# A change to a kernel

A Trainium2 kernel in raw Bass. Each change is traced through the code before it is run; then its result is given, and at the end why.

## The inputs

From the reference program:

~~~python
D_MODEL = 1024
BATCH = 1
SEQ = 256
DEPTH = 2
GRID_W = 64
CTX_LEN = 256
N_MIXERS = 2
EXPAND = 2
E_HY = EXPAND * D_MODEL
FILTER_EMB = 33
FILTER_WIDTH = 64
DECAY_TARGET = 1e-2
FAST_DECAY_PCT = 0.3
SLOW_DECAY_PCT = 1.5
MAX_DECAY = math.log(DECAY_TARGET) / FAST_DECAY_PCT
MIN_DECAY = math.log(DECAY_TARGET) / SLOW_DECAY_PCT
HEAD_DIM = 128
N_HEADS = (EXPAND * D_MODEL) // HEAD_DIM
N_KV = N_HEADS // 4
GROUP = N_HEADS // N_KV
QD = N_HEADS * HEAD_DIM
KVD = N_KV * HEAD_DIM
ROPE_AXIS_DIM = HEAD_DIM // 2
ROPE_THETA = 10000.0
Q_BLOCK = 128
EPS = 1e-6
W_LRU = D_MODEL // 2
LRU_BLOCKS = 8
LRU_C = 8.0
CONV_K = 4
SSM_HEAD_DIM = 64
SSM_D_INNER = D_MODEL
SSM_HEADS = SSM_D_INNER // SSM_HEAD_DIM
SSM_GROUPS = 2
SSM_STATE = 128
SSM_CHUNK = 128
SSM_CONV_CH = SSM_D_INNER + 2 * SSM_GROUPS * SSM_STATE
ATTN_HEAD_DIM = 64
ATTN_Q_HEADS = (D_MODEL // 2) // ATTN_HEAD_DIM
ATTN_KV_HEADS = 2
WINDOW = 128
ATTN_BLOCK = WINDOW
IN_COLS = sum(_SEG)
PEER_HEADS = 8
def setup_inputs(seed=0):
    out = dict(first_inputs(seed))
    for name, value in second_inputs(seed + 1).items():
        if name != "x":
            out[name + "_2"] = value
    return out
def setup_inputs(seed=0):
    import zlib
    import numpy as np
    out = dict(_drawn_inputs(seed))
    spreads = {}
    factors = {'hy_conv_b': 3.066,
     'hy_fb1': 6.618,
     'hy_fb2': 5.535,
     'hy_fb3': 4.985,
     'hy_freq': 4.307,
     'at_q_g': 7.492,
     'at_k_g': 8.0,
     'rg_conv_b_2': 3.534,
     'rg_ba_2': 64.0,
     'rg_bx_2': 47.316,
     'ssm_conv_b_2': 4.157,
     'ssm_d_2': 6.722,
     'ssm_norm_g_2': 5.216,
     'attn_sinks_2': 8.0}
    for name, (base, spread) in spreads.items():
        noise = np.random.default_rng([zlib.crc32(name.encode()), seed]).standard_normal(out[name].shape)
        drawn = base * np.exp(spread * noise) if base else spread * noise
        out[name] = __import__('jax').numpy.asarray(drawn.astype(out[name].dtype))
    for name, factor in factors.items():
        out[name] = (out[name] * factor).astype(out[name].dtype)
    return out
~~~

## The kernel

This version passes the check below. Parts that the changes do not touch are left out, as marked.

~~~python
from contextlib import ExitStack
import numpy as np
import concourse.bass as bass
from concourse import mybir
ALU = mybir.AluOpType
ACT = mybir.ActivationFunctionType
AX_X = mybir.AxisListType.X
F32 = mybir.dt.float32
F32R = mybir.dt.float32r
U32 = mybir.dt.uint32
P = 128
D = 1024
T = 256
T2 = 2 * T
KT = D // P
DEPTH = 2
CHUNK = 2048
UNITS = 4
UNIT = CHUNK // UNITS
RING = 4
E_HY = 2 * D
ADA_EARLY, ADA_LATE = 8, 16
CT = E_HY // P
HEADS, KV_HEADS = 16, 4
LRU_T, XBC_T, Z_T, Q_T = 4, 12, 8, 4
SSM_HEADS, SSM_GROUPS = 16, 2
PEER_HEADS, NKEYS, TOPK = 8, 128, 16
# ... lines 28 to 33 stand in the diff
HYC = [("re", 2 * T), ("im", 2 * T), ("sn", 2 * T), ("rex", 2 * P), ("ire", 2 * T), ("iim", 2 * T),
       ("z", T)]
ROPE = [("cos", T), ("sin", T), ("rot", P)]
VEC1 = [("c", 16), ("norm_g", 16), ("ada_b", 48), ("conv_w", 144), ("conv_b", 48), ("hy_d", 16), ("q_g", 1),
        ("k_g", 1), ("fb", 3), ("freq", 1), ("emb_g", 8), ("emb_b", 8), ("fw", 192)]
LAYER = [("rg_w", 16), ("rg_b", 4), ("ba", 4), ("bx", 4), ("lam", 4), ("ssm_w", 48), ("ssm_b", 12),
         ("dt_bias", 1), ("a_log", 1), ("ssm_d", 8), ("ssm_g", 8), ("ln1_g", 8), ("ln1_b", 8), ("ln2_g", 8),
         ("ln2_b", 8), ("sinks", 8)]
WIDE = [("w_dt", 128), ("keys", 256), ("rg_wax", 1024), ("amask", 2 * T)]
def columns(table):
    at, out = 0, {}
    for name, n in table:
        out[name] = (at, n)
        at += n
    return out, at
class Uses:
    def __init__(self, n):
        self.n, self.base = n, 0
    def at(self, off, i=0, per=0):
        k = self.base + off
        return k % self.n, (k // self.n + i * (per // self.n) if per else k // self.n)
def program(nc, A, out):
    ctx = ExitStack()
    with ctx:
# ... lines 58 to 63 left out
        def table(name, layout):
            at, n = columns(layout)
            t = sb(name, [P, n])
            return t, {k: t[:, a:a + m] for k, (a, m) in at.items()}
        wring = sb("wring", [P, RING, CHUNK])
        const_t, C = table("const_t", CONST)
        wide_t, WD = table("wide_t", WIDE)
        lay_t, LV = [], []
        for l in range(DEPTH):
            t, v = table(f"lay{l}_t", LAYER)
            lay_t.append(t)
            LV.append(v)
# ... lines 76 to 83 left out
        def arena_r(name, at, words):
            return nc.alloc_sbuf_tensor_at(name, [P, words], F32R, offset=base + 4 * (RES + at))
        vec_t = arena[:, ARENA - VEC:]
        V1 = {k: vec_t[:, a:a + m] for k, (a, m) in columns(VEC1)[0].items()}
        class Carve:
            def __init__(self, at=0, mem=arena):
                self.at, self.mem = at, mem
            def take(self, *shape):
                n = int(np.prod(shape))
                ap = self.mem[:, self.at:self.at + n]
                self.at += n
                assert self.at <= ARENA, self.at
                if len(shape) == 2:
                    ap = ap.rearrange("p (a b) -> p a b", a=shape[0])
                if len(shape) == 3:
                    ap = ap.rearrange("p (a b c) -> p a b c", a=shape[0], b=shape[1])
                if len(shape) == 4:
                    ap = ap.rearrange("p (a b c d) -> p a b c d", a=shape[0], b=shape[1], c=shape[2])
                return ap
        def view(ap, a):
            return ap.rearrange("p (a b) -> p a b", a=a)
        bank = [ctx.enter_context(nc.psum_tensor(f"bank{b}", [P, 512], F32)) for b in range(8)]
        H1_R = view(arena_r("h1_r", 0, 2 * KT * T2)[:, :], 2 * KT)
        H1_HI, H1_LO = H1_R[:, 0:KT, :], H1_R[:, KT:, :]
        c1 = Carve(2 * KT * T2)
        YG_AT = c1.at
        YG = c1.take(CT, T2)
        YG_HI = H1_R
        YG_LO = view(arena_r("yg_r", YG_AT, CT * T2)[:, :], CT)
# ... lines 113 to 122 left out
        PR4_AT = c1.at
# ... lines 124 to 130 left out
        end1 = c1.at
        ADAROW = arena[:, YG_AT:YG_AT + ADA_EARLY * 256].rearrange("p (n c) -> p n c", n=ADA_EARLY)
        HF = Carve(YG_AT + 2 * 3072).take(4, T)
        keep = BLOCKS * T + 2 * UNITS * UNIT
# ... lines 135 to 137 left out
        assert keep + 5 * P <= ARENA - VEC
# ... lines 139 to 142 left out
        TM1 = Carve(PR4_AT).take(KT, T2)
        assert PR4_AT + KT * T2 <= BLOCKS * T
        c2 = Carve(2 * KT * T2)
# ... lines 146 to 162 left out
        assert max(c2.at, end1) <= BLOCKS * T, (c2.at, end1)
        OG = arena[:, 0:HEADS * T].rearrange("p (h t) -> p h t", h=HEADS)
        og_r = H1_R.rearrange("p a t -> p (a t)")
        OG_LO, OG_HI = view(og_r[:, 0:HEADS * T], HEADS), view(og_r[:, HEADS * T:2 * HEADS * T], HEADS)
        c3 = Carve()
# ... lines 168 to 170 left out
        PRJ_AT = c3.at
        PRJ = c3.take(34, T)
        MIX_AT = c3.at
        MIX = c3.take(16, T)
        RG_AT = c3.at
# ... lines 176 to 190 left out
        end3 = c3.at
        MIX_LO = view(arena_r("mix_lo", MIX_AT, 16 * T)[:, :], 16)
        MIX_HI = view(arena_r("mix_hi", PRJ_AT, 16 * T)[:, :], 16)
# ... lines 194 to 201 left out
        G = arena[:, 0:BLOCKS * T].rearrange("p (j t) -> p j t", j=BLOCKS)
        c5 = Carve(0, arena_r("peer_r", BLOCKS * T, 2 * UNITS * UNIT + 4 * T))
        SPLIT = c5.take(UNITS, 2, UNIT)
        GPR = c5.take(2, 2, T)
        GA = Carve(BLOCKS * T + c5.at).take(T)
        c5 = Carve(BLOCKS * T)
        OHA = c5.take(8, P)
        OHB = c5.take(8, P)
        PAIR = c5.take(3, T)
        assert end3 <= BLOCKS * T
# ... lines 212 to 220 stand in the diff
        NR = 2 * PEER_HEADS
        BV = c6.take(NR, TOPK)
# ... lines 223 to 232 stand in the diff
        h_hi = view(res_r[:, KT * T:], KT)
        h_lo1 = view(arena_r("h_lo1", MIX_AT + 8 * T, KT * T)[:, :], KT)
        h_lo2 = view(res_r[:, 0:KT * T], KT)
        vec_in = sem("vec_in")
        tables_in = sem("tables_in")
        x_in = sem("x_in")
        late_landed = sem("late_landed")
        late_done = sem("late_done")
        late_used = sem("late_used")
        lru_done = sem("lru_done")
        w_landed = sems("w_landed", RING)
        chunk_done = sems("chunk_done", RING)
        split_hi = sem("split_hi")
        split_lo = sem("split_lo")
        unit_used = sem("unit_used")
# ... lines 248 to 250 left out
        bank_free = sems("bank_free", 2)
# ... lines 252 to 266 left out
        W = Uses(RING)
        B = [Uses(1), Uses(1)]
        stored = sem("stored")
        def wide(ap, axis, n):
            shape = list(ap.shape)
            shape.insert(axis, n)
            return ap.unsqueeze(axis).to_broadcast(shape)
        def col(ap, c):
            return ap.unsqueeze(2)[:, c, :]
# ... lines 276 to 287 stand in the diff
            full, rest = divmod(n, RING)
            if full > 1:
                with e.Fori(0, full) as i:
                    for j in range(RING):
                        yield i, j
            else:
                for j in range(full * RING):
                    yield 0, j
            for j in range(rest):
                yield full, j
        def slot_of(name, i, j):
            k = first[name] + j
            return k % RING, k // RING + i
        def bank_of(name, i, j):
            b = (first[name] + j) % 2
            return b, uses[name][b] + j // 2 + (RING // 2) * i
        def wait_chunk(pe, name, i, j):
            s, r = slot_of(name, i, j)
            pe.wait_ge(w_landed[s], 16 * (r + 1))
            return wring[:, s, :]
        def wait_done(e, name, i, j):
            s, r = slot_of(name, i, j)
            e.wait_ge(chunk_done[s], r + 2)
        def stream_chunk(sp, name, src, i, j, idx):
            s, r = slot_of(name, i, j)
            sp.wait_ge(chunk_done[s], r + 1)
            sp.dma_start(wring[:, s, :], src[idx]).then_inc(w_landed[s], 16)
# ... lines 315 to 321 stand in the diff
            at += n * UNITS
        def unit_of(name, i, q):
            return split_first[name] + UNITS * RING * i + q
        def raw_quarter(name, i, j, q):
            return wring[:, slot_of(name, i, j)[0], q * UNIT:(q + 1) * UNIT]
        def hi_quarter(act, name, i, j, q, n, buf):
            s, r = slot_of(name, i, j)
            act.wait_ge(w_landed[s], 16 * (r + 1))
            act.wait_ge(unit_used, n + 1)
            act.activation(SPLIT[:, buf, 0, :], raw_quarter(name, i, j, q), ACT.Copy).then_inc(split_hi, 1)
        def lo_quarter(v, name, i, j, q, n, buf, last):
            v.wait_ge(split_hi, n + 1)
            v.tensor_tensor(SPLIT[:, buf, 1, :], raw_quarter(name, i, j, q), SPLIT[:, buf, 0, :].bitcast(F32),
                            ALU.subtract).then_inc(split_lo, 1)
            if last:
                v.drain().then_inc(chunk_done[slot_of(name, i, j)[0]], 1)
        def split_activations(v, src, hi, lo):
            n = src.shape[1] // 2
            for k in range(2):
                v.tensor_copy(hi[:, k * n:(k + 1) * n, :], src[:, k * n:(k + 1) * n, :])
            v.drain()
            for k in range(2):
                v.tensor_tensor(lo[:, k * n:(k + 1) * n, :], src[:, k * n:(k + 1) * n, :],
                                hi[:, k * n:(k + 1) * n, :].bitcast(F32), ALU.subtract)
        def mm3(pe, out_ap, w_hi, w_lo, x_hi, x_lo, start, stop, **kw):
            pe.matmul(out_ap, w_hi, x_hi, start=start, stop=False, **kw)
            pe.matmul(out_ap, w_hi, x_lo, start=False, stop=False, **kw)
            return pe.matmul(out_ap, w_lo, x_hi, start=False, stop=stop, **kw)
        piece = lambda ap, q: ap[:, 4 * q:4 * q + 4, :]
        def parts_scalar(act, src, hi):
            for q in range(UNITS):
                act.activation(piece(hi, q), piece(src, q), ACT.Copy).then_inc(part_hi, 1)
        def parts_vector(v, src, hi, lo, base):
            for q in range(UNITS):
                v.wait_ge(part_hi, base + q + 1)
                v.tensor_tensor(piece(lo, q), piece(src, q), piece(hi, q).bitcast(F32), ALU.subtract).then_inc(part_lo, 1)
        def product3(pe, name, n, x_hi, x_lo, width, kt, parts=None):
            for i, j in turns(pe, n):
                b, u = bank_of(name, i, j)
                pe.wait_ge(bank_free[b], u + 1)
                for q in range(UNITS):
                    c = unit_of(name, i, UNITS * j + q)
                    pe.wait_ge(split_lo, c + 1)
                    if parts is not None:
                        pe.wait_ge(part_lo, parts + q + 1)
                    for m in range(UNIT // P):
                        t, k = divmod(q * (UNIT // P) + m, kt)
                        w = slice(m * P, (m + 1) * P)
                        mm = mm3(pe, bank[b][:, t * width:(t + 1) * width], SPLIT[:, q, 0, w], SPLIT[:, q, 1, w],
                                 x_hi[:, k, :], x_lo[:, k, :], k == 0, k == kt - 1)
                    mm.then_inc(unit_used, 1)
        def ahead(e, n, work, drain, started=False):
            full, rest = divmod(n, RING)
            if not started:
                work(0, 0)
            if full > 1:
                with e.Fori(0, full - 1) as i:
                    for j in range(RING):
# ... lines 380 to 382 left out
            for j in range(n - RING * lead):
                if RING * lead + j + 1 < n:
                    work(lead, j + 1)
                drain(lead, j)
        def hi_chunk(act, name):
            def work(i, j):
                for q in range(UNITS):
                    hi_quarter(act, name, i, j, q, unit_of(name, i, UNITS * j + q), q)
            return work
        def hi_rest(act, name):
            work = hi_chunk(act, name)
            for j in range(1, 8):
                work(0, j)
        def lo_chunk(v, name):
            def work(i, j):
                for q in range(UNITS):
                    lo_quarter(v, name, i, j, q, unit_of(name, i, UNITS * j + q), q, q == UNITS - 1)
            return work
        def wait_product(e, name, i, j):
            e.wait_ge(unit_used, unit_of(name, i, UNITS * j + UNITS - 1) + 1 + UNITS)
# ... lines 403 to 406 left out
        def ada_rows_of(pe, ap, w):
            for k in range(KT):
                q = slice(32 * (k % 4), 32 * (k % 4) + 32)
# ... lines 410 to 415 left out
        def ada_tensor(pe):
# ... lines 417 to 421 left out
            for j in range(ADA_EARLY):
                w = wait_chunk(pe, "ada", j // RING, j % RING)
                b, u = bank_of("ada", j // RING, j % RING)
                pe.wait_ge(bank_free[b], u + 1)
# ... lines 426 to 436 left out
        def ada_vector(v):
            for j in range(ADA_EARLY):
                b, _ = bank_of("ada", j // RING, j % RING)
                wait_done(v, "ada", j // RING, j % RING)
                v.tensor_copy(ADAROW[:, j, :], bank[b][:, 0:256]).then_inc(bank_free[b], 1)
# ... lines 442 to 458 left out
        def rms_scalar(act, l):
# ... lines 460 to 465 left out
            act.activation(H1_HI[:, :, T:T2], TM1[:, :, T:T2], ACT.Copy).then_inc(h_ready, 1)
# ... lines 467 to 476 left out
        def rms_vector(v, l):
# ... lines 478 to 486 left out
            v.tensor_tensor(H1_LO[:, :, T:T2], TM1[:, :, T:T2], H1_HI[:, :, T:T2].bitcast(F32),
                            ALU.subtract).then_inc(h_ready, 1)
# ... lines 489 to 552 left out
        def hyena_sync(sp, w_src, dec_src, w4_src):
            with sp.Fori(0, CT // 2) as i:
                for j in range(2):
                    sp.wait_ge(kb_ready, 2 * i + j + 1)
                    sp.dma_start(DEC[:, j, 0:512], dec_src[2 * i + j]).then_inc(dec_landed[j], 16)
                    sp.dma_start(DEC[0:64, j, 512:], w4_src[2 * i + j]).then_inc(dec_landed[j], 16)
                    for q in range(2):
                        stream_chunk(sp, "hy_in", w_src, i, 2 * j + q, i * RING + 2 * j + q)
        def tile_product3(pe, name, i, j, t, width):
            pe.wait_ge(bank_free[t], uses[name][t] + j + RING * i + 1)
            for q in (2 * t, 2 * t + 1):
                pe.wait_ge(split_lo, unit_of(name, i, UNITS * j + q) + 1)
# ... lines 565 to 569 left out
                mm.then_inc(unit_used, 1)
        def wait_tile(e, name, i, j, t):
            e.wait_ge(unit_used, unit_of(name, i, UNITS * j + 2 * t + 1) + 1 + UNITS)
# ... lines 573 to 636 left out
        def hyena_scalar(act):
# ... lines 638 to 643 left out
            with act.Fori(0, CT // 2) as i:
                for j in range(2):
# ... lines 646 to 653 left out
                    act.activation(KNORM[:, 0:1], bank[4][:, 2 * P:2 * P + 1], ACT.Copy).then_inc(kspec_ready, 1)
                    hi(i, 2 * j + 1, 1)
                    act.wait_ge(late_done, c + 2)
                    act.activation(LROW, bank[2][:, 0:256], ACT.Copy).then_inc(ada_rows, 1)
                    act.wait_ge(t_done, c + 1)
                    act.activation(UT, bank[5][:, :], ACT.Copy).then_inc(ut_ready, 1)
# ... lines 660 to 662 left out
                    act.activation(ZS1, bank[1][:, :], ACT.Silu).then_inc(bank_free[1], 1)
                    act.drain().then_inc(zs_ready, 1)
                    hi(i, 2 * j + 2, 1)
        def two(ap):
            return ap.rearrange("p (s t) -> p s t", s=2)
        def hyena_vector(v):
# ... lines 669 to 688 left out
            def head(i, j):
# ... lines 690 to 696 left out
                v.tensor_tensor(view(KSD[:, 1, :], 2), kb[:, :, 0, :], kb[:, :, 1, :],
                                ALU.subtract).then_inc(ksd_ready, 1)
                wait_tile(v, "hy_in", i, 2 * j, 0)
                conv(c, 0, bank[0][:, :]).then_inc(bank_free[0], 1)
                lo(i, 2 * j + 1, 0)
                wait_tile(v, "hy_in", i, 2 * j, 1)
                conv(c, 1, bank[1][:, :]).then_inc(bank_free[1], 1)
                v.drain()
                v.tensor_tensor(U, CX[:, 0, :], CX[:, 1, :], ALU.mult).then_inc(u_ready, 1)
            def tail(i, j):
# ... lines 707 to 709 left out
                conv(c, 2, bank[0][:, :]).then_inc(bank_free[0], 1)
# ... lines 711 to 746 left out
        def add_gated(v, name, l, seqs):
            def add(i, j):
                n = i * RING + j
                b, _ = bank_of(name, i, j)
# ... lines 751 to 755 left out
                a.then_inc(bank_free[b], 1)
# ... lines 757 to 783 left out
        def kv_scalar(act):
            def drain_head(i, g):
                wait_tile(act, "kv", i, g, 0)
                act.activation(KR[:, g, :], bank[0][:, :], ACT.Copy).then_inc(bank_free[0], 1)
                wait_tile(act, "kv", i, g, 1)
                act.activation(VR[:, g, :], bank[1][:, :], ACT.Copy).then_inc(bank_free[1], 1)
            ahead(act, KV_HEADS, hi_chunk(act, "kv"), drain_head)
# ... lines 791 to 794 left out
        def gather(act, name, dst, func, n, started=False):
            def drain_bank(i, j):
                b, _ = bank_of(name, i, j)
                wait_product(act, name, i, j)
                act.activation(dst[:, i * RING + j, :], bank[b][:, :], func).then_inc(bank_free[b], 1)
            ahead(act, n, hi_chunk(act, name), drain_bank, started)
        pairs = lambda ap: ap.rearrange("p (n a) t -> p n (a t)", a=2)
# ... lines 802 to 816 left out
        def prep_scalar(act):
# ... lines 818 to 820 left out
            for g in range(KV_HEADS):
                act.wait_ge(vt_done, g + 1)
                act.activation(VR[:, g, :], bank[6 + g % 2][:, :], ACT.Copy).then_inc(v_ready, 1)
# ... lines 824 to 887 left out
        def heads_scalar(act):
# ... lines 889 to 898 left out
            def pair(g, pp, more):
# ... lines 900 to 906 left out
                if pp == 0:
                    act.wait_ge(og_done, 2 * n + 2)
                    act.activation(VS, view2(VR[:, g, :], 4), ACT.Copy).then_inc(vs_ready, 1)
                if more:
                    root(n + 1)
                for q in range(4):
                    act.wait_ge(pt_done, 4 * n + q + 1)
                    act.activation(PTV[:, q // 2, :, (q % 2) * P:(q % 2 + 1) * P], view2(bank[4 + q][:, :], 4),
                                   ACT.Copy).then_inc(pt_ready, 1)
# ... lines 916 to 918 left out
        def heads_vector(v):
# ... lines 920 to 922 left out
            def normed(n):
# ... lines 924 to 926 left out
                v.scalar_tensor_tensor(QN, pairs(QR)[:, n, :], V1["q_g"], RSA, ALU.mult, ALU.mult).then_inc(qn_ready, 1)
# ... lines 928 to 972 left out
        def norm_scalar(act, q, centred):
            act.wait_ge(ln_sum, q + 1)
            act.activation(MU, bank[2][:, 0:T], ACT.Copy, scale=1.0 / D).then_inc(ln_mu, 1)
# ... lines 976 to 979 left out
        def norm_vector(v, q, src, centred, g, b, dst, parts):
            v.drain().then_inc(ln_in, 1)
            v.wait_ge(ln_mu, q + 1)
            v.tensor_tensor(centred, src, wide(MU, 1, KT), ALU.subtract).then_inc(ln_xc, 1)
            v.wait_ge(ln_sd, q + 1)
            v.reciprocal(RS, RS)
            v.drain()
            v.tensor_tensor(centred, centred, wide(RS, 1, KT), ALU.mult)
            v.drain()
            for k in range(KT):
                v.tensor_scalar(dst[:, k, :], centred[:, k, :], g[:, k:k + 1], b[:, k:k + 1], ALU.mult, ALU.add)
            v.drain()
            if parts:
                split_activations(v, dst, *parts)
            v.drain().then_inc(h_new, 1)
# ... lines 995 to 1038 left out
        def proj_scalar(act, l):
            name = f"proj{l}"
            def drain_bank(i, j):
                b, _ = bank_of(name, i, j)
                wait_product(act, name, i, j)
                act.activation(PRJ2[:, i * RING + j, :], bank[b][:, :], ACT.Copy).then_inc(bank_free[b], 1)
            ahead(act, 17, hi_chunk(act, name), drain_bank)
# ... lines 1046 to 1048 left out
            act.activation(SROW[0:16, 3, 0:1], LV[l]["a_log"][0:16, :], ACT.Exp).then_inc(alog_out, 1)
# ... lines 1050 to 1113 left out
        def lru_vector(v, l):
# ... lines 1115 to 1121 left out
            for t in range(4):
                work(2, t)
                b, u = bank_of(name, 0, t // 2)
                v.wait_ge(bank_free[b], u + 2)
# ... lines 1126 to 1181 left out
        def ssm_tensor(pe, l):
            pe.wait_ge(cols_ready, l + 1)
            with pe.Fori(0, SSM_GROUPS) as g:
# ... lines 1185 to 1201 left out
                def output(t):
                    m = 4 * n + t
                    par = t % 2
# ... lines 1205 to 1229 left out
        def ssm_scalar(act, l):
            with act.Fori(0, SSM_GROUPS) as g:
# ... lines 1232 to 1235 left out
                for t in range(-1, 4):
                    if t < 3:
                        m, par = 4 * n + t + 1, (t + 1) % 2
                        act.wait_ge(x_conv, m + 1)
                        act.activation(XS[:, par, :], CV, ACT.Silu).then_inc(x_ready, 1)
# ... lines 1241 to 1245 left out
                        act.activation(ST0, bank[6][:, 0:P], ACT.Copy).then_inc(st_ready, 1)
# ... lines 1247 to 1252 left out
        def ssm_vector(v, l):
# ... lines 1254 to 1260 left out
            with v.Fori(0, SSM_GROUPS) as g:
# ... lines 1262 to 1269 left out
                def decayed(t):
                    par = t % 2
# ... lines 1272 to 1274 left out
                    v.tensor_tensor(EX1[:, par], EX1[:, par], wide(BC[:, 1, P:2 * P], 1, 2), ALU.mult).then_inc(m_ready, 1)
                def inputs(t):
                    m, par, tile = 4 * n + t, t % 2, 4 * g + t
# ... lines 1278 to 1311 left out
        def window_tensor(pe, l):
# ... lines 1313 to 1316 left out
            def scores(m0):
                m, par = 4 * l + m0, m0 % 2
# ... lines 1319 to 1328 left out
            for m0 in range(4):
                m, par = 4 * l + m0, m0 % 2
                if m0 < 3:
                    scores(m0 + 1)
                for hh in range(2):
                    pe.wait_ge(sw_p, 2 * m + hh + 1)
                    for k, src in enumerate((0, T, T + P)):
                        mm = pe.transpose(bank[6 + hh][:, k * P:(k + 1) * P], SM[par][:, hh, src:src + P], ident)
# ... lines 1337 to 1339 left out
                for hh in range(2):
                    q = slice(hh * 64, hh * 64 + 64)
# ... lines 1342 to 1346 left out
        def window_scalar(act, l):
            act.wait_ge(lru_done, l + 1)
            act.wait_ge(vtk_mm, l + 1)
            act.activation(VTK, view(bank[2][:, 0:2 * P], 2), ACT.Copy).then_inc(vtk_ready, 1)
            act.activation(QS[:, 0, :], PRJ[:, Q0, :], ACT.Copy).then_inc(qs_ready, 1)
            for m0 in range(4):
                m, par = 4 * l + m0, m0 % 2
                if m0 < 3:
                    act.activation(QS[:, 1 - par, :], PRJ[:, Q0 + m0 + 1, :], ACT.Copy).then_inc(qs_ready, 1)
                sm, st = SM[par], ST[par]
# ... lines 1357 to 1362 left out
                for hh in range(2):
                    act.wait_ge(sw_t, 2 * m + hh + 1)
                    act.activation(PT3[:, hh, :], bank[6 + hh][:, 0:3 * P], ACT.Copy).then_inc(sw_tc, 1)
        def window_vector(v, l):
            sinks = LV[l]["sinks"].rearrange("p (m h) -> p m h", h=2)
            v.drain().then_inc(lru_done, 1)
            def maxima(m0):
                sm, st = SM[m0 % 2], ST[m0 % 2]
                for hh in range(2):
                    c = slice(2 * hh, 2 * hh + 2)
                    v.wait_ge(sw_done, 2 * (4 * l + m0) + hh + 1)
                    v.scalar_tensor_tensor(sm[:, hh, :], bank[4 + hh][:, :], HALF_SCALE, WD["amask"], ALU.mult, ALU.add)
                    v.drain()
                    v.reduce_max(st[:, 0, c], view(sm[:, hh, :], 2), AX_X)
                    v.drain()
                    v.tensor_scalar(st[:, 1, c], st[:, 0, c], sinks[:, m0, hh:hh + 1], -1.0, ALU.max, ALU.mult)
                    v.drain()
                    v.tensor_scalar(st[:, 3, c], st[:, 1, c], sinks[:, m0, hh:hh + 1], None, ALU.add).then_inc(sw_max, 1)
            maxima(0)
            for m0 in range(4):
                m, sm, st = 4 * l + m0, SM[m0 % 2], ST[m0 % 2]
                for hh in range(2):
                    c = slice(2 * hh, 2 * hh + 2)
# ... lines 1386 to 1390 left out
                    v.tensor_tensor(view(sm[:, hh, :], 2), view(sm[:, hh, :], 2), wide(st[:, 4, c], 2, T),
                                    ALU.mult).then_inc(sw_p, 1)
                if m0 < 3:
                    maxima(m0 + 1)
                v.wait_ge(sw_pv, m + 1)
                v.tensor_copy(MIX[:, 12 + m0, :], bank[3][:, 0:T]).then_inc(sw_out, 1)
            v.drain().then_inc(mix_ready, 1)
        def residual_vector(v, l):
            def add(i, j):
                n = i * RING + j
                b, _ = bank_of(f"out{l}", i, j)
                wait_product(v, f"out{l}", i, j)
                v.scalar_tensor_tensor(tmp[:, n, :], h[:, n, :], ALPHA, bank[b][:, 0:T], ALU.mult,
                                       ALU.add).then_inc(bank_free[b], 1)
# ... lines 1405 to 1409 left out
        g_done = sem("g_done")
        g_in = sem("g_in")
        acc_zero = sem("acc_zero")
        u_done = sem("u_done")
        gp_ready = sem("gp_ready")
        G4 = G.rearrange("p j (n t) -> p n t j", t=4)
        GROUPS = T // 4
        def peer_units(e, name, unit, begin=None, middle=None):
            def step(i, j, more):
                n = UNITS * j + 2
                if more:
                    unit(i, j + 1, 0, unit_of(name, i, n), 2)
                if middle:
                    middle(i, j)
                if more:
                    unit(i, j + 1, 1, unit_of(name, i, n + 1), 3)
                    n += 2
                unit(i, j, 2, unit_of(name, i, n), n % UNITS)
                unit(i, j, 3, unit_of(name, i, n + 1), (n + 1) % UNITS)
            for q in range(2):
# ... lines 1430 to 1440 stand in the diff
            pe.wait_ge(q8_ready, l + 1)
            for f in range(8):
                tt, hp = f // 4, f % 4
                if f >= 4:
                    pe.wait_ge(sc_in, 8 * l + f - 3)
                for a in range(2):
# ... lines 1447 to 1452 stand in the diff
                    mm = pe.transpose(bank[2 + tt][:, q * P:(q + 1) * P], IJG[:, q, tt * P:(tt + 1) * P], ident)
                mm.then_inc(ijt_done, 1)
            with pe.Fori(0, GROUPS // 2) as i:
                for half in range(2):
                    x = GROUPS * l + 2 * i + half
                    pe.wait_ge(hot, x + 1)
                    pe.wait_ge(g_in, x + 1)
                    for s in range(4):
                        mm = pe.matmul(bank[4 + half][:, s * P:(s + 1) * P], OHA[:, 4 * half + s, :],
                                       OHB[:, 4 * half + s, :], start=True, stop=True)
                    mm.then_inc(g_done, 1)
            def tensor_unit(i, j, q, n, buf):
                if q == 0:
                    b, use = bank_of(name, i, j)
                    pe.wait_ge(bank_free[b], use + 1)
                if q == 2:
                    pe.wait_ge(gp_ready, BLOCKS * l + RING * i + j + 3)
                    if j == 0:
                        pe.wait_ge(acc_zero, l + 1)
                pe.wait_ge(split_lo, n + 1)
                for m in range(4):
                    w = slice(m * P, (m + 1) * P)
                    w_hi, w_lo = SPLIT[:, buf, 0, w], SPLIT[:, buf, 1, w]
                    if q < 2:
                        k = 4 * q + m
                        mm = mm3(pe, bank[bank_of(name, i, j)[0]][:, 0:T], w_hi, w_lo, h_hi[:, k, :], h_lo2[:, k, :],
                                 k == 0, k == KT - 1)
                    else:
                        d = 4 * (q - 2) + m
                        mm = mm3(pe, bank[4 + d // 2][:, (d % 2) * T:(d % 2 + 1) * T], w_hi, w_lo, GPR[:, j % 2, 0, :],
# ... lines 1483 to 1488 stand in the diff
                b, _ = bank_of(f"wq{l}", i, j)
                wait_product(act, f"wq{l}", i, j)
                act.activation(pairs(Q8)[:, j, :], bank[b][:, :], ACT.Copy).then_inc(bank_free[b], 1)
            ahead(act, 4, hi_chunk(act, f"wq{l}"), drain_q)
            act.drain().then_inc(q8_ready, 1)
            for f in range(8):
                act.wait_ge(sc_done, 8 * l + f + 1)
# ... lines 1496 to 1503 stand in the diff
            a.then_inc(pair_ready, 1)
# ... lines 1505 to 1511 stand in the diff
                act.wait_ge(gp_ready, BLOCKS * l + RING * i + j + 2)
# ... lines 1513 to 1518 stand in the diff
            v.drain()
            for a in range(TOP):
                v.max_index(I16[:, a, 0:8], V16[:, a, 0:8], WK[:, a, 0, 0:width])
                v.match_replace(WK[:, a, 1, 0:width], V16[:, a, 0:8], WK[:, a, 0, 0:width], -3.0e38)
            v.drain()
            for a in range(TOP):
                v.max(V16[:, a, 8:16], WK[:, a, 1, 0:width])
            v.drain()
# ... lines 1527 to 1529 left out
        def peer_vector(v, l):
            name = f"peer{l}"
            by_turn = lambda ap: ap.rearrange("p (n a) k -> p n a k", a=TOP)
            work = lo_chunk(v, f"wq{l}")
# ... lines 1534 to 1536 left out
            with v.Fori(0, 2 * ROWS // TOP) as i:
# ... lines 1538 to 1544 left out
            with v.Fori(0, NR // TOP) as i:
                for a in range(TOP):
                    v.tensor_tensor(view(WK[:, a, 0, :], TOPK), wide(tv4[:, i, a, 0, :], 2, TOPK),
                                    wide(tv4[:, i, a, 1, :], 1, TOPK), ALU.add)
                v.drain()
                top16(v, TOPK * TOPK)
# ... lines 1551 to 1553 left out
            g0 = view(IJG[:, 0, :], NR)
            v.tensor_tensor(g0, BV, wide(BV[:, :, 0], 2, TOPK), ALU.subtract).then_inc(gate_in, 1)
# ... lines 1556 to 1562 left out
            eq, eq2 = EQ.rearrange("p n (k a) -> p (n k) a", a=TOPK), EQ2.rearrange("p n (k a) -> p (n k) a", a=TOPK)
            for m in range(2):
                v.drain()
                v.tensor_tensor(eq, wide(PAF[:, m, :], 2, TOPK), wide(iota[:, 0:TOPK], 1, NR * TOPK), ALU.is_equal)
                v.drain()
                v.tensor_tensor(EQ2.rearrange("p n (k a) -> p n k a", a=TOPK), EQ.rearrange("p n (k a) -> p n k a", a=TOPK),
                                wide(tif[:, :, m, :], 2, TOPK), ALU.mult)
                v.drain()
                v.reduce_sum(IJG[:, 1 + m, :], eq2, AX_X)
            v.wait_ge(gate_exp, l + 1)
            v.reduce_sum(MXS[:, 0, :], g0, AX_X)
            v.drain()
            v.reciprocal(MXS[:, 1, :], MXS[:, 0, :])
            v.drain()
            v.tensor_tensor(g0, g0, wide(MXS[:, 1, :], 2, TOPK), ALU.mult)
# ... lines 1578 to 1585 stand in the diff
                        v.tensor_scalar(OHA[:, t, :], iota, pair[:, 1, i, t, :], pair[:, 0, i, t, :],
# ... lines 1587 to 1592 stand in the diff
            a.then_inc(acc_zero, 1)
            def gate(i, j):
                b, use = bank_of(name, i, j)
                v.wait_ge(bank_free[b], use + 2)
                v.wait_ge(unit_used, unit_of(name, i, UNITS * j - 2) + UNITS)
                g_hi, g_lo = GPR[:, j % 2, 0, :], GPR[:, j % 2, 1, :]
                v.tensor_tensor(GA, GA, G[:, i * RING + j, :], ALU.mult)
                v.drain()
                v.tensor_copy(g_hi, GA)
# ... lines 1602 to 1608 stand in the diff
            v.drain()
            for b in range(4):
                v.scalar_tensor_tensor(pairs(tmp)[:, b, :], pairs(h_lo2)[:, b, :].bitcast(F32), ALPHA,
                                       pairs(tmp)[:, b, :], ALU.mult, ALU.add)
        block = ctx.enter_context(nc.Block())
        @block.sync
        def _(sp):
            sp.dma_start(vec_t, A["vec"]).then_inc(vec_in, 16)
            for j in range(2):
                stream_chunk(sp, "ada", A["w_ada"], 0, j, j)
            sp.dma_start(const_t[:], A["const"]).then_inc(tables_in, 16)
            sp.dma_start(hyc_t, A["hyc"]).then_inc(tables_in, 16)
            for j in range(2, RING):
                stream_chunk(sp, "ada", A["w_ada"], 0, j, j)
            sp.dma_start(X, A["xin"]).then_inc(x_in, 16)
            for j in range(RING, ADA_EARLY):
                stream_chunk(sp, "ada", A["w_ada"], j // RING, j % RING, j)
            hyena_sync(sp, A["w_hy"], A["decay"], A["w4"])
            for l in range(DEPTH):
                sp.dma_start(lay_t[l][:], A["lay"][l]).then_inc(wide_in, 16)
            sp.dma_start(wide_t[:], A["wide"][0]).then_inc(wide_in, 16)
            stream(sp, "hy_out", A["w_hyout"], 8)
            stream(sp, "kv", A["w_kv"], 4)
            stream(sp, "q", A["w_q"], 8)
            stream(sp, "z", A["w_z"], 8)
            stream(sp, "at_out", A["w_atout"], 8)
            for l in range(DEPTH):
# ... lines 1636 to 1642 stand in the diff
        @block.gpsimd
        def _(pool):
            with pool.Fori(0, ADA_LATE) as c:
                pool.wait_ge(late_done, c + 1)
                pool.dma_start(LATE, A["w_ada"][ADA_EARLY + c]).then_inc(late_landed, 16)
            pool.wait_ge(h_ready, 4)
            pool.dma_start(rope_t, A["rope"]).then_inc(rope_in, 16)
        @block.scalar
        def _(act):
# ... lines 1652 to 1662 left out
            gather(act, "q", pairs(QR), ACT.Copy, 8, started=True)
            hi_chunk(act, "z")(0, 0)
            prep_scalar(act)
            gather(act, "z", pairs(ZG), ACT.Silu, 8, started=True)
            heads_scalar(act)
            hi_chunk(act, "at_out")(0, 0)
# ... lines 1669 to 1673 left out
            for l in range(DEPTH):
# ... lines 1675 to 1679 left out
                hi_chunk(act, f"out{l}")(0, 0)
# ... lines 1681 to 1683 left out
                norm_scalar(act, 2 * l + 1, tmp)
                peer_scalar(act, l)
                norm_scalar(act, 2 * l + 2, tmp)
        @block.vector
        def _(v):
# ... lines 1689 to 1699 left out
            parts_vector(v, OG, OG_HI, OG_LO, UNITS)
            add_gated(v, "at_out", 1, 1)
            v.wait_ge(wide_in, 48)
            norm_vector(v, 0, X[:, :, 0:T], PRJ[:, 0:8, :], V1["emb_g"], V1["emb_b"], h, (h_hi, h_lo1))
            v.sem_inc(ys_ready, 1)
            v.sem_inc(sw_out, 1)
            v.sem_inc(gp_ready, 2)
            for l in range(DEPTH):
                lru_vector(v, l)
                rows_vector(v, l)
                ssm_vector(v, l)
                window_vector(v, l)
# ... lines 1712 to 1718 stand in the diff
        @block.tensor
        def _(pe):
            for s in chunk_done:
                pe.sem_inc(s, 1)
            for s in bank_free:
                pe.sem_inc(s, 1)
            pe.sem_inc(unit_used, UNITS)
            pe.sem_inc(late_done, 1)
            filter_tensor(pe)
# ... lines 1728 to 1740 left out
            product3(pe, "at_out", 8, OG_HI, OG_LO, T, 16, parts=UNITS)
            norm_tensor(pe, 0, X)
            pe.sem_inc(rg_act, 2)
            pe.sem_inc(g_done, 2)
            pe.sem_inc(g_in, 2)
            for l in range(DEPTH):
# ... lines 1747 to 1751 left out
                product3(pe, f"out{l}", 8, MIX_HI, MIX_LO, T, 16, parts=(2 + l) * UNITS)
                norm_tensor(pe, 2 * l + 1, tmp)
                peer_tensor(pe, l)
                norm_tensor(pe, 2 * l + 2, tmp)
# ... lines 1756 to 1810 left out
def layout(a):
# ... lines 1812 to 1849 left out
    at = a["at_w_in"][0]
# ... lines 1851 to 1858 left out
    for l in range(DEPTH):
        w = a["w_in_2"][l]
        heads = [hd for m in range(4) for hd in (m, m + 4)]
        wq = w[:, 3600:4112].reshape(D, 8, 64)[:, heads].reshape(D, 512)
# ... lines 1863 to 1882 left out
~~~

## The check

Each version is built for the chip and then run in the instruction-level simulator with its race detector on. The run must end, and the outputs must be finite and agree with the reference within bounds. A version can fail by a data race, a semaphore race, a deadlock, NaN or inf, wrong values, a read of memory that it has not written, or a refusal by the build. The simulator fills memory that was never written with NaN and refuses most reads of bytes that still belong to an earlier tile.

## Change 1, to the kernel above

~~~diff
--- before.py
+++ after.py
@@ -28,6 +28,8 @@
 ROWS = 2 * PEER_HEADS
 TOP = 16
 BLOCKS = NKEYS
+EARLY = 32
+MAIN = BLOCKS - EARLY
 ALPHA = (2 * DEPTH) ** 0.25
 LOG1P_TERMS = [1.0 / n for n in (15, 13, 11, 9, 7, 5, 3)]
 CONST = [("ident", P), ("ones", P), ("iota", P), ("causal", P), ("eps6", 1), ("eps5", 1), ("sel", 2)]
@@ -212,9 +214,11 @@
         c6 = Carve()
         Q8 = c6.take(PEER_HEADS, T)
         SC = c6.take(2 * ROWS, NKEYS)
+        HX = c6.take(KT, T)
         TV = c6.take(2 * ROWS, TOPK)
         TIU = c6.take(2 * ROWS, TOPK).bitcast(U32)
         TIF = c6.take(2 * ROWS, TOPK)
+        WK_AT = c6.at
         WK = c6.take(TOP, 2, 256)
         V16 = c6.take(TOP, TOPK)
         I16 = c6.take(TOP, TOPK).bitcast(U32)
@@ -223,10 +227,12 @@
         BPU = c6.take(NR, TOPK).bitcast(U32)
         PAU = c6.take(2, NR * TOPK).bitcast(U32)
         PAF = c6.take(2, NR * TOPK)
+        IJG = c6.take(3, NR * TOPK)
+        MXS = c6.take(3, NR)
+        assert c6.at <= MAIN * T, c6.at
+        c6 = Carve(WK_AT)
         EQ = c6.take(NR, TOPK * TOPK)
         EQ2 = c6.take(NR, TOPK * TOPK)
-        IJG = c6.take(3, NR * TOPK)
-        MXS = c6.take(3, NR)
         X = view(res[:, :], KT)
         h = view(res[:, 0:KT * T], KT)
         tmp = view(res[:, KT * T:], KT)
@@ -276,12 +282,13 @@
         PHASES = [("ada", ADA_EARLY, 1), ("hy_in", 32, 2), ("hy_out", 8, 1), ("kv", 4, 2), ("q", 8, 1), ("z", 8, 1),
                   ("at_out", 8, 1)]
         for l in range(DEPTH):
-            PHASES += [(f"proj{l}", 17, 1), (f"out{l}", 8, 1), (f"wq{l}", 4, 1), (f"peer{l}", BLOCKS, 1)]
+            PHASES += [(f"proj{l}", 17, 1), (f"out{l}", 8, 1), (f"wq{l}", 4, 1), (f"pre{l}", EARLY // 2, 1),
+                       (f"peer{l}", MAIN, 1), (f"post{l}", EARLY // 2, 0)]
         first, uses, at, used = {}, {}, 0, [0, 0]
         for name, n, banks in PHASES:
             first[name], uses[name] = at, list(used)
             for k in range(n):
-                for b in ((0, 1) if banks == 2 else ((at + k) % 2,)):
+                for b in {0: (), 1: ((at + k) % 2,), 2: (0, 1)}[banks]:
                     used[b] += 1
             at += n
         def turns(e, n):
@@ -315,7 +322,13 @@
         def stream(sp, name, src, n):
             for i, j in turns(sp, n):
                 stream_chunk(sp, name, src, i, j, i * RING + j)
-        SPLIT_PHASES = [(name, n) for name, n, _ in PHASES if name != "ada"]
+        def stream_pairs(sp, name, src):
+            for i, j in turns(sp, EARLY // 2):
+                s, r = slot_of(name, i, j)
+                sp.wait_ge(chunk_done[s], r + 1)
+                sp.dma_start(wring[:, s, :].rearrange("p (a c) -> p a c", a=2),
+                             src[MAIN // 2 + RING * i + j]).then_inc(w_landed[s], 16)
+        SPLIT_PHASES = [(name, n) for name, n, _ in PHASES if name != "ada" and name[:3] != "pre"]
         split_first, at = {}, 0
         for name, n in SPLIT_PHASES:
             split_first[name] = at
@@ -1430,11 +1443,11 @@
                 unit(0, 0, q, unit_of(name, 0, q), q)
             if begin:
                 begin()
-            with e.Fori(0, BLOCKS // RING - 1) as i:
+            with e.Fori(0, MAIN // RING - 1) as i:
                 for j in range(RING):
                     step(i, j, True)
             for j in range(RING):
-                step(BLOCKS // RING - 1, j, j < RING - 1)
+                step(MAIN // RING - 1, j, j < RING - 1)
         def peer_tensor(pe, l):
             name = f"peer{l}"
             product3(pe, f"wq{l}", 4, h_hi, h_lo2, T, KT)
@@ -1447,6 +1460,15 @@
                     mm = pe.matmul(bank[2 + f % 4][:, a * 256:(a + 1) * 256], Q8[:, 2 * hp + a, tt * P:(tt + 1) * P],
                                    WD["keys"], start=True, stop=True)
                 mm.then_inc(sc_done, 1)
+            for i, j in turns(pe, EARLY // 2):
+                w = wait_chunk(pe, f"pre{l}", i, j)
+                b, u = bank_of(f"pre{l}", i, j)
+                pe.wait_ge(bank_free[b], u + 1)
+                for e in range(2):
+                    for k in range(KT):
+                        mm = pe.matmul(bank[b][:, e * T:(e + 1) * T], w[:, (e * KT + k) * P:(e * KT + k + 1) * P],
+                                       HX[:, k, :], start=(k == 0), stop=(k == KT - 1))
+                mm.then_inc(chunk_done[slot_of(f"pre{l}", i, j)[0]], 1)
             pe.wait_ge(ijg_ready, l + 1)
             for tt in range(2):
                 for q in range(3):
@@ -1483,6 +1505,19 @@
                                  GPR[:, j % 2, 1, :], False, True, skip_group_check=True)
                 mm.then_inc(unit_used, 1)
             peer_units(pe, name, tensor_unit)
+            name = f"post{l}"
+            for i, j in turns(pe, EARLY // 2):
+                for q in range(UNITS):
+                    par, m0 = q // 2, KT // 2 * (q % 2)
+                    if q % 2 == 0:
+                        pe.wait_ge(gp_ready, BLOCKS * l + MAIN + 2 * (RING * i + j) + par + 3)
+                    pe.wait_ge(split_lo, unit_of(name, i, UNITS * j + q) + 1)
+                    for m in range(4):
+                        w, d = slice(m * P, (m + 1) * P), m0 + m
+                        mm = mm3(pe, bank[4 + d // 2][:, (d % 2) * T:(d % 2 + 1) * T], SPLIT[:, q, 0, w],
+                                 SPLIT[:, q, 1, w], GPR[:, par, 0, :], GPR[:, par, 1, :], False, True,
+                                 skip_group_check=True)
+                    mm.then_inc(unit_used, 1)
         def peer_scalar(act, l):
             name = f"peer{l}"
             def drain_q(i, j):
@@ -1496,8 +1531,19 @@
                 act.activation(SC[:, 4 * f:4 * f + 4, :], view(bank[2 + f % 4][:, :], 4), ACT.Copy).then_inc(sc_in, 1)
             if l + 1 < DEPTH:
                 act.dma_start(wide_t[:], A["wide"][l + 1]).then_inc(wide_in, 16)
+            def early(i, j):
+                b, _ = bank_of(f"pre{l}", i, j)
+                wait_done(act, f"pre{l}", i, j)
+                act.activation(pairs(G)[:, MAIN // 2 + RING * i + j, :], bank[b][:, :], ACT.Gelu).then_inc(bank_free[b], 1)
+            last = EARLY // 2 // RING - 1
+            with act.Fori(0, last) as i:
+                for j in range(RING):
+                    early(i, j)
+            early(last, 0)
             act.wait_ge(gate_in, l + 1)
             act.activation(IJG[:, 0, :], IJG[:, 0, :], ACT.Exp).then_inc(gate_exp, 1)
+            for j in range(1, RING):
+                early(last, j)
             for tt in range(2):
                 act.wait_ge(ijt_done, 2 * l + tt + 1)
                 a = act.activation(PAIR[:, :, tt * P:(tt + 1) * P], view(bank[2 + tt][:, 0:3 * P], 3), ACT.Copy)
@@ -1505,7 +1551,8 @@
             with act.Fori(0, GROUPS // 2) as i:
                 for half in range(2):
                     act.wait_ge(g_done, GROUPS * l + 2 * i + half + 3)
-                    act.activation(G4[:, 2 * i + half], view(bank[4 + half][:, :], 4), ACT.Copy).then_inc(g_in, 1)
+                    act.activation(G4[:, 2 * i + half, :, 0:MAIN], view(bank[4 + half][:, :], 4)[:, :, 0:MAIN],
+                                   ACT.Copy).then_inc(g_in, 1)
             def gelu(i, j):
                 b, _ = bank_of(name, i, j)
                 act.wait_ge(unit_used, unit_of(name, i, UNITS * j) + UNITS)
@@ -1513,6 +1560,8 @@
                 act.activation(GA, bank[b][:, 0:T], ACT.Gelu).then_inc(bank_free[b], 1)
             peer_units(act, name, lambda *a: hi_quarter(act, name, *a),
                        begin=lambda: act.wait_ge(unit_used, unit_of(name, 0, 2) + UNITS), middle=gelu)
+            for i, j in turns(act, EARLY // 2):
+                hi_chunk(act, f"post{l}")(i, j)
         def top16(v, width):
             for a in range(TOP):
                 v.max(V16[:, a, 0:8], WK[:, a, 0, 0:width])
@@ -1578,8 +1627,12 @@
             v.drain().then_inc(ijg_ready, 1)
             v.wait_ge(pair_ready, l + 1)
             pair = PAIR.rearrange("p q (n t) -> p q n t", t=8).unsqueeze(4)
-            with v.Fori(0, GROUPS // 2) as i:
-                for half in range(2):
+            act_done = lambda x: G4[:, x, :, MAIN:]
+            v.drain()
+            def gated(half, x):
+                v.wait_ge(g_in, GROUPS * l + x + 3)
+                v.tensor_tensor(act_done(x), view(bank[4 + half][:, :], 4)[:, :, MAIN:], act_done(x), ALU.mult)
+            def hots(i, half):
                     v.wait_ge(g_done, GROUPS * l + 2 * i + half + 1)
                     for s in range(4):
                         t = 4 * half + s
@@ -1587,6 +1640,16 @@
                                         ALU.is_equal, ALU.mult)
                         a = v.tensor_scalar(OHB[:, t, :], iota, pair[:, 2, i, t, :], None, ALU.is_equal)
                     a.then_inc(hot, 1)
+            hots(0, 0)
+            with v.Fori(0, GROUPS // 2 - 1) as i:
+                hots(i, 1)
+                gated(0, 2 * i)
+                hots(i + 1, 0)
+                gated(1, 2 * i + 1)
+            hots(GROUPS // 2 - 1, 1)
+            gated(0, GROUPS - 2)
+            gated(1, GROUPS - 1)
+            v.drain()
             v.wait_ge(g_in, GROUPS * (l + 1) + 2)
             for b in range(4, 8):
                 a = v.memset(bank[b][:, :], 0.0)
@@ -1602,7 +1665,19 @@
                 v.drain()
                 v.tensor_tensor(g_lo, GA, g_hi.bitcast(F32), ALU.subtract).then_inc(gp_ready, 1)
             peer_units(v, name, lambda i, j, q, n, buf: lo_quarter(v, name, i, j, q, n, buf, q == 3), middle=gate)
-            v.wait_ge(unit_used, unit_of(name, 0, UNITS * BLOCKS) + UNITS)
+            name = f"post{l}"
+            def kept(i, j, par):
+                v.wait_ge(unit_used, unit_of(name, i, UNITS * j + 2 * par) - 2 + UNITS)
+                g, g_hi, g_lo = G[:, MAIN + 2 * (RING * i + j) + par, :], GPR[:, par, 0, :], GPR[:, par, 1, :]
+                v.tensor_copy(g_hi, g)
+                v.drain()
+                v.tensor_tensor(g_lo, g, g_hi.bitcast(F32), ALU.subtract).then_inc(gp_ready, 1)
+            for i, j in turns(v, EARLY // 2):
+                for q in range(UNITS):
+                    if q % 2 == 0:
+                        kept(i, j, q // 2)
+                    lo_quarter(v, name, i, j, q, unit_of(name, i, UNITS * j + q), q, q == UNITS - 1)
+            v.wait_ge(unit_used, unit_of(name, 0, UNITS * EARLY // 2) + UNITS)
             for b in range(4):
                 v.scalar_tensor_tensor(pairs(tmp)[:, b, :], pairs(h_hi)[:, b, :].bitcast(F32), ALPHA, bank[4 + b][:, :],
                                        ALU.mult, ALU.add)
@@ -1636,7 +1711,10 @@
                 stream(sp, f"proj{l}", A[f"w_proj{l}"], 17)
                 stream(sp, f"out{l}", A[f"w_out{l}"], 8)
                 stream(sp, f"wq{l}", A[f"w_wq{l}"], 4)
-                stream(sp, f"peer{l}", A[f"w_peer{l}"], BLOCKS)
+                two = A[f"w_peer{l}"].rearrange("(n a) p c -> n p a c", a=2)
+                stream_pairs(sp, f"pre{l}", two[:, :, :, 0:KT * P])
+                stream(sp, f"peer{l}", A[f"w_peer{l}"], MAIN)
+                stream_pairs(sp, f"post{l}", two[:, :, :, KT * P:])
             sp.wait_ge(h_new, 2 * DEPTH + 1)
             sp.dma_start(out, h).then_inc(stored, 16)
             sp.wait_ge(stored, 16)
@@ -1712,7 +1790,7 @@
                 lo_chunk(v, f"out{l}")(0, 0)
                 parts_vector(v, MIX, MIX_HI, MIX_LO, (2 + l) * UNITS)
                 residual_vector(v, l)
-                norm_vector(v, 2 * l + 1, tmp, tmp, LV[l]["ln1_g"], LV[l]["ln1_b"], h, (h_hi, h_lo2))
+                norm_vector(v, 2 * l + 1, tmp, tmp, LV[l]["ln1_g"], LV[l]["ln1_b"], HX, (h_hi, h_lo2))
                 peer_vector(v, l)
                 norm_vector(v, 2 * l + 2, tmp, tmp, LV[l]["ln2_g"], LV[l]["ln2_b"], h,
                             (h_hi, h_lo1) if l < DEPTH - 1 else None)
~~~

### Trace

1. Hunks in order.
- `EARLY = 32`, `MAIN = 96`.
- The c6 carve gains `HX`. `EQ`/`EQ2` move onto `WK_AT`, and `IJG`/`MXS` move up.
- `PHASES` gains `pre` (16 chunks, one bank each) and `post` (16, none). `peer` shrinks to 96.
- `stream_pairs` is added, and the split phases skip `pre`.
- `peer_units` loops over MAIN.
- PE gains the plain fp32 `pre` products into banks 0/1 and the `post` accumulation into banks 4-7.
- ACT gains `early` (Gelu into G blocks 96-127), a narrowed G4 copy and the `post` hi splits.
- DVE gains `gated`, a reordered `hots`, and `kept`.
- SP gains the two paired streams.
- The ln1 norm writes `HX` instead of `h`.

2. Space of c6 in words. Q8 0-2048, SC to 6144, HX to 8192, TV/TIU/TIF to 9728 = WK_AT, WK (16·2·256) to 17920, V16 and I16 to 18432, BV and BPU to 18944, PAU and PAF to 19968, IJG to 20736, MXS to 20784. The assert limit is 96·256 = 24576, so it holds. EQ and EQ2 take 4096 each, 9728-17920, exactly WK. WK's shown uses are on the vector queue, and a `v.drain()` precedes the first EQ write. PAF, BV, TIF and IJG lie outside it.

3. HX. `split_activations(v, dst, *parts)` now reads HX and writes `h_hi` (the bytes of `tmp`) and `h_lo2` (the bytes of `h`). Does anyone still need `h` whole? The final residual rebuilds it as ALPHA·h_hi plus ALPHA·h_lo2, so it does not. HX's old bytes hold mixer data whose last reader is the out product, and `residual_vector` waits for that through `wait_product`. PE reads HX after the wq product, which already needed h_hi from the same norm. Both precede `v.drain().then_inc(h_new, 1)`. The wait before wq is in lines not shown, but it protects HX as it protects h_hi. The first overwriter of HX is the G4 copy, which waits on g_done, and those matmuls follow `pre` on PE. TensorE matmuls complete in program order, so this closes.

4. Ring and bank numbers, layer 0. proj starts at chunk 76, out 93, wq 101, pre 105, peer 121, post 217, proj1 233. Pre chunk 0 is slot 1, round 26. SP waits chunk_done[1] ≥ 27, PE waits w_landed ≥ 16·27, and the last matmul raises chunk_done to 28. `wait_done` asks for r+2 = 28. Each pre chunk uses one bank once: 8 uses of each bank, and `early` gives 8 increments of each. Peer starts with `used` after those, and post adds none, matching `{0: (), ...}`.

5. Can PE's and DVE's increments of chunk_done mix? PE's increment for round r follows w_landed, which follows SP's wait for the previous increment. The next DVE increment in that slot needs ACT's split_hi, issued after ACT's own `wait_done`. Within pre, chunk j+4 needs bank_free from j+2, itself after ACT passed j. No wait is met early.

6. Pre data. A pair chunk holds block a at a·1024. `(e * KT + k) * P` reads k at 128k, the same place as the old q·512+m·128. Indices 48..63 of `two` are blocks 96..127. Output is 512 fp32, one bank. The second half's `start` clears bits only after group one is complete, so no sum is lost. fp32 operands in SBUF and PSUM output are legal.

7. Early destination. `pairs(G)[:, 48+...]` is word 24576 upward, above 20784. The c3 scratch there belongs to the finished mixer. Bank 0/1 reads wait for the finished product.

8. Deadlock around Exp? ACT does 13 drains, then waits gate_in. PE may stall at pre chunk 15, which needs bank_free from chunk 13. DVE reaches gate_in from SC alone; all sc_in increments are earlier on ACT, and nothing in it waits for pre. Then Exp, drains 13-15, PE finishes and takes `ijg_ready`. It moves.

9. One-hot loop. g_in starts at 2, and after group x it is x+3, which is what `gated` waits for. First trips: hots x=0, hots x=1, gated 0 (g_in ≥ 3), hots x=2 (g_done ≥ 3, group 0 done), gated 1, then hots 3. Middle i=15: hots 31, gated 30, hots 32, gated 31. Last: i=30 ends with hots 62 and gated 61, then hots 63, gated 62, gated 63. All 64 are covered.

10. Does PE overwrite bank 4 while `gated` reads it? PE's write for group x+2 needs hot ≥ x+3, raised by `hots` for x+2. For x=0 that is issued after gated 0; for x=1, hots 3 comes after gated 1. VectorE is strict FIFO, per the Trainium skill's engine-queue statement on PSUM, and the increment rides on a later vector instruction. ACT's read of the same bank is finished, since g_in carries it. So no PSUM conflict appears: the skill's PSUM page makes even two simultaneous reads of a bank and quadrant an error, and that wait excludes it.

11. Are the Gelu values present for `act_done(x)`? ACT issues every `early` before its pair copies and g_in increments, on a strict FIFO queue. ACT writes j<96 and DVE j≥96: disjoint addresses. The multiply has one PSUM input and one SBUF input, which is legal.

12. SPLIT overlays OHA, OHB and PAIR. ACT's first peer hi split follows its last g_done wait, so group 63's matmuls and the vector reads feeding them are over. Pre does not touch SPLIT.

13. Peer tail. Block 94's down units are 380 and 381 (buffers 0, 1), and block 95's are 382 and 383 (2, 3). Post starts at 384, buffer 0. `hi_quarter` waits unit_used ≥ n+1, meaning unit n-4 is done. Consistent.

14. `kept`. For n=384 it waits 384-2+4, so units through 381 are done: GPR[0] was block 94's. For n=386, through 383: GPR[1] was block 95's. Middle, chunk 7 par 1: n=384+30=414, through 411, exactly the last reader of GPR[1]. No later unit is required, so no cycle. gp_ready: initial 2, +96, +idx+1, and PE waits 96+idx+3. Per layer 96+32 = 128 = BLOCKS, so layer 1's base holds.

15. Post data. q=0,1 is block par 0 with d 0-7; q=2,3 is par 1. `kept` reads block 96+2c+par, already multiplied. The final wait is for 64 units plus UNITS, covering the last one, before banks 4-7 are read.

16. Python details. `name` is rebound to post only after `peer_units` has traced its closures. `hots` has a deep but uniform indent. `two` is local to the sync function. `i + 1` indexes pair up to 31. The paired DMA keeps partitions in dim 0 on the SBUF side.

17. Weighing. No counter, buffer or address came out wrong. The riskiest access is DVE's new read of banks 4/5 in `gated`, closed by `v.wait_ge(g_in, GROUPS * l + x + 3)` before it and the later `a.then_inc(hot, 1)` after it, or for groups 62 and 63 the `v.drain()` before the memsets. The residual doubt is hidden scratch above word 24576 and the left-out wait ahead of wq. The forecast is that the version passes.

Verdict before the run: it passes the check (chance of passing: 85 in 100).

### Result

The version passed the check. It also gave the right result on a Trainium2 chip.

## Why change 1 passed

A near version failed with a data race:

~~~text
PsumBankConflict: PSUM bank conflict (core 0): DVE READ(bank4) and the earlier Activation READ(bank4) both use PSUM bank 4, partitions 0-31, and nothing orders them: the earlier instruction is Activation instruction #833 and engine DVE is only synchronized with Activation instructions through #832.
Prior Instruction I-2334 : ACT Activation out=[dt.float32@arena_51_set:R[Activation_tmp_2332][[38160, 128], [1, 4], [256, 96]]] in=[dt.float32@bank4_set:[[512, 128], [128, 4], [1, 96]], 0, 1, 0] func=ActivationFunctionType.Copy  update:S[g_in]++1
[cut]
~~~

From that version to this one:

~~~diff
--- before.py
+++ after.py
@@ -1631,5 +1631,5 @@
             v.drain()
             def gated(half, x):
-                v.wait_ge(g_done, GROUPS * l + x + 3)
+                v.wait_ge(g_in, GROUPS * l + x + 3)
                 v.tensor_tensor(act_done(x), view(bank[4 + half][:, :], 4)[:, :, MAIN:], act_done(x), ALU.mult)
             def hots(i, half):
@@ -1650,4 +1650,5 @@
             gated(0, GROUPS - 2)
             gated(1, GROUPS - 1)
+            v.drain()
             v.wait_ge(g_in, GROUPS * (l + 1) + 2)
             for b in range(4, 8):
~~~

Change 1 makes the vector engine a second reader of banks 4 and 5. For each group, the scalar engine copies columns `0:MAIN` of every token to `G4`, while `gated` multiplies columns `MAIN:` by the stored Gelu. Both need the same matmul group. Disjoint columns do not help: the Trainium skill's PSUM page says two engines on one bank and quadrant at once collide, reads against reads included.

`v.wait_ge(g_in, GROUPS * l + x + 3)` keeps them apart. `g_in` starts at 2, and only the scalar copies raise it, so `x + 3` means that copy `x` has ended. PE's next write to that bank, for group `x + 2`, needs `hot` at `x + 3`, raised by vector instructions issued after `gated` for `x`.

The near version waited on `g_done` at the same value. `g_done` also starts at 2, so that proves only that matmul group `x` has ended, which is the event that releases the scalar copy too. The message shows this: the Activation read of bank4 that does `S[g_in]++1` is #833, and DVE was synchronised only through #832. The DVE instruction is cut; it is likely the multiply in `gated(0, ...)`. In the kernel before the change the vector engine did not read these banks in this loop.

The trace in hindsight. The forecast was right. Step 10 decided it, with step 9's count: it asks about banks 4 and 5, notes that `g_in` carries the scalar read's completion, and cites the read-against-read rule that the near version then broke. The `chunk_done` counts 27 and 28, the 13 drains before Exp, units 380 to 384 and the 411 bound all recount. Step 3 (the out product's last reader, the wait ahead of wq) and step 7 (scratch above word 24576) rested partly on left-out lines. The passing run settles those two doubts for the checker, and the chip gave the right result as well.

To carry over. When a change gives a second engine a read of a PSUM bank and quadrant that another engine already drains, check that one of the two reads is ordered after the other's completion (here by a wait that counts it) and not only after the matmul's, even if the two read different columns.
